# A change to a kernel

A Trainium2 kernel in Tile. Each change is traced through the code before it is run; then its result is given, and at the end why.

## The inputs

From the reference program:

~~~python
D_MODEL = 1024
BATCH = 1
SEQ = 1024
DEPTH = 1
GRID_W = 64
CTX_LEN = 256
D_MIX = D_MODEL
NA_HEADS = 8
NA_HEAD_DIM = 64
NA_WIN_H = 8
NA_WIN_W = 16
NA_W = NA_HEADS * NA_HEAD_DIM
ML_HEADS = 4
ML_QK_DIM = 64
ML_V_DIM = 128
ML_QK_W = ML_HEADS * ML_QK_DIM
ML_V_W = ML_HEADS * ML_V_DIM
ML_CHUNK = 128
ML_N_GATES = 4 * ML_HEADS
CONV_K = 5
ROPE_BASE = 10000.0
N_EXPERTS = 16
CAPACITY_FACTOR = 2
D_FF = 2816
LN_EPS = 1e-5
DEEPNORM_ALPHA = (2.0 * DEPTH) ** 0.25
DEEPNORM_BETA = (8.0 * DEPTH) ** -0.25
SPLITS = (NA_W, 2 * NA_W, 3 * NA_W, 3 * NA_W + ML_QK_W, 3 * NA_W + 2 * ML_QK_W, 3 * NA_W + 2 * ML_QK_W + ML_V_W, 3 * NA_W + 2 * ML_QK_W + 2 * ML_V_W)
D_IN = 3 * NA_W + 2 * ML_QK_W + 2 * ML_V_W + ML_N_GATES
kernel_name = "hybrid_natten_mlstm_ec_moe_dit_layer"
_drawn_inputs = setup_inputs
def setup_inputs(seed: int = 0) -> dict:
    key = jax.random.key(seed)
    ks = jax.random.split(key, 20)
    f32 = jnp.float32
    D = D_MODEL
    nrm = lambda k, shape, scale: jax.random.normal(k, shape, f32) * scale
    gate_base = np.concatenate([np.zeros(ML_HEADS), np.linspace(3.0, 6.0, ML_HEADS),
                                np.zeros(ML_HEADS), np.linspace(3.0, 6.0, ML_HEADS)]).astype(np.float32)
    return {
        "x": nrm(ks[0], (BATCH, SEQ, D), 1.0),
        "c": nrm(ks[1], (BATCH, D), 1.0),
        "ctx": nrm(ks[2], (BATCH, CTX_LEN, D), 1.0),
        "c_ctx": nrm(ks[3], (D,), 1.0),
        "w_ada": nrm(ks[4], (DEPTH, D, 6 * D), 0.5 * D ** -0.5),
        "b_ada": nrm(ks[5], (DEPTH, 6 * D), 0.02),
        "w_in": nrm(ks[6], (DEPTH, D, D_IN), D ** -0.5),
        "b_gate": jnp.asarray(gate_base)[None, :] + nrm(ks[7], (DEPTH, ML_N_GATES), 0.1),
        "conv_qk": nrm(ks[8], (DEPTH, CONV_K, 2 * ML_QK_W), CONV_K ** -0.5),
        "na_rel_bias": nrm(ks[9], (DEPTH, NA_HEADS, 2 * NA_WIN_H - 1, 2 * NA_WIN_W - 1), 0.1),
        "ml_norm_g": 1.0 + nrm(ks[10], (DEPTH, ML_V_W), 0.02),
        "w_out": nrm(ks[11], (DEPTH, D_MIX, D), DEEPNORM_BETA * D_MIX ** -0.5),
        "ln1_g": 1.0 + nrm(ks[12], (DEPTH, D), 0.02),
        "ln1_b": nrm(ks[13], (DEPTH, D), 0.02),
        "w_router": nrm(ks[14], (DEPTH, D, N_EXPERTS), D ** -0.5),
        "w_expert_gate": nrm(ks[15], (DEPTH, N_EXPERTS, D, D_FF), D ** -0.5),
        "w_expert_up": nrm(ks[16], (DEPTH, N_EXPERTS, D, D_FF), D ** -0.5),
        "w_expert_down": nrm(ks[17], (DEPTH, N_EXPERTS, D_FF, D), DEEPNORM_BETA * D_FF ** -0.5),
        "ln2_g": 1.0 + nrm(ks[18], (DEPTH, D), 0.02),
        "ln2_b": nrm(ks[19], (DEPTH, D), 0.02),
    }
def setup_inputs(seed=0):
    import zlib
    import numpy as np
    out = dict(_drawn_inputs(seed))
    spreads = {}
    factors = {'ctx': 4.282,
     'b_ada': 7.351,
     'na_rel_bias': 64.0,
     'ml_norm_g': 34.573,
     'ln1_g': 2.859,
     'ln1_b': 2.734,
     'ln2_g': 8.48,
     'ln2_b': 8.259}
    for name, (base, spread) in spreads.items():
        noise = np.random.default_rng([zlib.crc32(name.encode()), seed]).standard_normal(out[name].shape)
        drawn = base * np.exp(spread * noise) if base else spread * noise
        out[name] = jnp.asarray(drawn.astype(out[name].dtype))
    for name, factor in factors.items():
        out[name] = (out[name] * factor).astype(out[name].dtype)
    return out
~~~

## The kernel

This version passes the check below. Parts that the changes do not touch are left out, as marked.

~~~python
from contextlib import ExitStack
import numpy as np
import concourse.bass as bass
import concourse.tile as tile
from concourse import mybir
F32 = mybir.dt.float32
F32R = mybir.dt.float32r
BF16 = mybir.dt.bfloat16
I32 = mybir.dt.int32
AF = mybir.ActivationFunctionType
ALU = mybir.AluOpType
AX = mybir.AxisListType
PSUM = bass.MemoryType.PSUM
DRAM = bass.MemoryType.DRAM
D = 1024
SEQ = 1024
CTX = 256
NH = 8
MH = 4
NE = 16
# ... lines 21 to 29 left out
NKEY = {(rb, cb): ROWN[rb] * COLN[cb] for rb, cb in UNITS}
KOFF = {}
_o = 0
for _u in UNITS:
# ... lines 34 to 41 stand in the diff
    COFF[_n] = _o
    _o += 8 * _w
WTOT = _o
def _half_cols(base):
    h = np.arange(MH)[:, None] * 64
    j = np.concatenate([np.arange(16), np.arange(32, 48)])
    return (base + h + j).reshape(-1), (base + h + j + 16).reshape(-1)
def _chunk_cols():
    out = {}
    for n, base in (("qm", 1536), ("km", 1792)):
        a, b = _half_cols(base)
        out[n] = np.concatenate([a, b])
    out["vm0"] = np.concatenate([np.arange(2048, 2304), np.arange(3072, 3088)])
    out["vm1"] = np.arange(2304, 2560)
    out["va0"] = np.arange(1024, 1280)
    out["va1"] = np.arange(1280, 1536)
    out["om0"] = np.arange(2560, 2816)
# ... lines 59 to 77 left out
def _tables():
# ... lines 79 to 84 left out
    rope = np.stack([np.cos(ang), np.sin(ang)], 1).astype(f)
    p = np.arange(128)
    ident = np.eye(128, dtype=f)
# ... lines 88 to 91 left out
    cst = np.concatenate([ident, tri_f, tri_b, neg_f, neg_b], 1).astype(f)
    slots = np.tile(p.astype(f)[None, :], (128, 1))
    before = (p[None, :] < p[:, None]).astype(f)
# ... lines 95 to 98 left out
def prep(inp):
    a = {k: np.asarray(v) for k, v in inp.items()}
    def kt(m):
        return np.ascontiguousarray(m.reshape(8, 128, -1).transpose(1, 0, 2))
    cols = _chunk_cols()
    w_in = a["w_in"][0]
    wp = np.concatenate([kt(w_in[:, cols[n]]).reshape(128, -1) for n, _ in CHUNKS], 1)
# ... lines 106 to 109 left out
    tab = np.concatenate([a["na_rel_bias"][0].reshape(NH, -1), np.full((NH, 1), NEG, np.float32)], 1)
    bias = tab[:, _bias_index()]
    cc = np.stack([a["c"][0], a["c_ctx"]], 1)
    b_ada = a["b_ada"][0]
    rope, cst = _tables()
    def rows(v):
        return np.ascontiguousarray(np.broadcast_to(v[None, :], (128, v.shape[0])))
    out = {
# ... lines 118 to 124 stand in the diff
        "w_in": wp, "bias": np.ascontiguousarray(bias), "rope": rope, "cst": cst, "w_out": kt(a["w_out"][0]),
        "misc": np.ascontiguousarray(np.concatenate(
            [kt(cc).reshape(128, 16), b_ada[:2048].reshape(2, 8, 128).transpose(2, 1, 0).reshape(128, 16),
             rows(a["b_gate"][0]), a["ml_norm_g"][0].reshape(4, 128).T, conv.reshape(128, 20)], 1)),
        "b_ada2": np.ascontiguousarray(b_ada[2048:].reshape(32, 128)),
        "lnv": np.ascontiguousarray(np.stack([a[n][0] for n in ("ln1_g", "ln1_b", "ln2_g", "ln2_b")])),
        "w_router": kt(a["w_router"][0]),
# ... lines 132 to 134 left out
def f32(ap):
    return ap.bitcast(F32)
class K:
    def __init__(self, nc, tc, ctx, d, o):
        self.nc, self.tc, self.ctx, self.d, self.o = nc, tc, ctx, d, o
    def pool(self, **kw):
        return self.tc.tile_pool(reuse_waits="tile", **kw)
    def consts(self):
        nc, tc, d, ctx = self.nc, self.tc, self.d, self.ctx
        self.dram = ctx.enter_context(tc.tile_pool(name="dram", bufs=1, space=DRAM))
        self.cp = cp = ctx.enter_context(tc.tile_pool(name="cp", bufs=1))
# ... lines 146 to 148 left out
        self.b_ada = misc[:, 16:32].rearrange("p (a b) -> p a b", b=2)
        self.b_gate, self.mlg = misc[:, 32:48], misc[:, 48:52]
        self.conv = misc[:, 52:72].rearrange("p (a b) -> p a b", b=5)
        self.cst = cp.tile([128, 906], F32, name="cst")
        cst = self.cst[:, 0:640].rearrange("p (a b) -> p a b", a=5)
        self.ident = cst[:, 0, :]
        self.negm = (cst[:, 3, :], cst[:, 4, :])
        self.slots, self.before, self.tid = self.cst[:, 640:768], self.cst[:, 768:896], self.cst[:, 896:906]
# ... lines 157 to 161 left out
        self.zeros = cp.tile([128, 256], F32, name="zeros")
        nc.vector.memset(self.zeros, 0.0)
# ... lines 164 to 167 left out
        dr = self.dram
        self.AQ = [dr.tile([2, 128, SEQ], F32, name=f"AQ{p}") for p in range(4)]
        self.AK = [dr.tile([2, 128, SEQ + CTX], F32, name=f"AK{p}") for p in range(4)]
# ... lines 171 to 178 stand in the diff
        self.H2 = dr.tile([SEQ, D], F32, name="H2")
        self.ACC = dr.tile([SEQ, D], F32, name="ACC")
        self.AFF = cp.tile([128, 8, NE], F32, name="AFF")
        self.MIX = dr.tile([2, D, SEQ], F32, name="MIX")
    def consts_late(self):
        self.nc.sync.dma_start(self.cst, self.d["cst"])
# ... lines 185 to 191 stand in the diff
        self.up = es.enter_context(self.pool(name="up", bufs=1))
        self.wp = es.enter_context(self.pool(name="wp", bufs=2))
        self.ev = es.enter_context(self.pool(name="ev", bufs=2))
        self.mg = es.enter_context(self.pool(name="mg", bufs=1))
        self.pa = es.enter_context(self.pool(name="pa", bufs=3, space=PSUM))
        self.pm = es.enter_context(self.pool(name="pm", bufs=1, space=PSUM))
# ... lines 198 to 206 stand in the diff
            ahead += cost
            while ahead > 0:
                next(fill)
                next(fill)
                ahead -= 2.1
        cs.close()
        with self.pool(name="mp", bufs=1) as self.mp:
            for _ in self.mlstm():
                next(fill, None)
            for _ in fill:
                pass
        es.close()
    def bank(self, tag):
        return self.pm.tile([128, 512], F32, name=f"ps_{tag}", tag=tag)
    def start(self):
        nc, d, cv, up = self.nc, self.d, self.cv, self.up
        sc = up.tile([128, 8, 2], F32, name="sc")
        nc.scalar.activation(sc, self.cc, AF.Silu)
        mod = up.tile([128, 8, 2, 2], F32, name="mod")
        nc.vector.tensor_scalar(self.b_ada[:, :, 1], self.b_ada[:, :, 1], 1.0, None, op0=ALU.add)
        self.W = {}
        for n in ("km", "qm"):
            self.W[n] = [self.wp.tile([128, 8, 272], F32R, name=x) for x in ("wH", "wL")]
        banks = {("km", 0): [self.pa.tile([128, 512], F32, name="ps_in", tag="a") for _ in range(3)],
                 ("km", 1): [self.bank(t) for t in "sn"], ("qm", 0): [self.bank(t) for t in "kx"]}
        groups = [(n, m, 512 * i, 256 if i == 2 else 512, ps) for (n, m), bs in banks.items() for i, ps in enumerate(bs)]
# ... lines 233 to 244 stand in the diff
                o = COFF[n] + 256 * k
                nc.sync.dma_start(ws[k][:, i, :256], d["w_in"][:, o:o + 256])
        def ada(k):
            if k % 2:
                for i in range(2):
                    for c in range(2):
# ... lines 251 to 276 stand in the diff
                ms = slice(128 * m, 128 * m + 128)
# ... lines 278 to 313 stand in the diff
        width = dict(CHUNKS)
        pend = []
        todo = iter([(n, q) for n in order[1:] for q in range(4)])
        st = {}
        def load():
            n, q = next(todo, (None, 0))
            if n:
                w = width[n]
                o = COFF[n] + 2 * q * w
                t = st[n, q] = self.wp.tile([128, 2, 272], F32, name="ws", bufs=3)
                nc.gpsimd.dma_start(t[:, :, :w], d["w_in"][:, o:o + 2 * w].rearrange("p (k w) -> p k w", k=2))
        def convert(n, q):
            if q == 0:
                self.W[n] = [self.wp.tile([128, 8, 272], F32R, name=x) for x in ("wH", "wL")]
            H, L = self.W[n]
            s, w, t = slice(2 * q, 2 * q + 2), width[n], st.pop((n, q))
# ... lines 330 to 339 left out
        for _ in range(3):
            load()
        for ci, n in enumerate(order):
            nxt = order[ci + 1] if ci + 1 < len(order) else None
            if n == "qm":
                pieces = [("c", 1, t0, 512, hh) for t0 in (0, 512) for hh in range(2)]
            elif n[0] == "p":
                pieces = [("c", m, t0, 512, hh) for m in range(2) for t0 in (0, 512) for hh in range(2)]
                pieces.append(("c", 1, 1024, 256, None))
            else:
                pieces = [("t", t, 0, width[n], None) for t in range(8 if n[:2] == "om" else 10)]
            if n == "qm":
                ps = self.pa.tile([128, 512], F32, name="ps_in", tag="a")
                H, L = self.W["km"]
                for k in range(8):
                    for i, (a, b) in enumerate(((H, self.uH), (L, self.uH), (H, self.uL))):
                        nc.tensor.matmul(ps[:, :256], a[:, k, 128:256], b[:, k, SEQ:], start=(k == 0 and i == 0),
                                         stop=(k == 7 and i == 2))
                pend.append(lambda ps=ps: self.take_xp("km", 1, SEQ, CTX, ps))
                yield
# ... lines 360 to 366 stand in the diff
                H, L = self.W[n]
                ks = range(8) if hh is None else range(4 * hh, 4 * hh + 4)
                for k in ks:
                    for i in range(3):
                        if kind == "c":
                            a, b = ((H, self.uH), (L, self.uH), (H, self.uL))[i]
                            l, r = a[:, k, 128 * m:128 * m + 128], b[:, k, t0:t0 + w]
                        else:
                            a, b = ((self.uH, H), (self.uH, L), (self.uL, H))[i]
                            l, r = a[:, k, 128 * m:128 * m + 128], b[:, k, :w]
                        nc.tensor.matmul(ps[:, :w], l, r, start=(k == 0 and i == 0), stop=(k == 7 and i == 2))
                yield
                while pend:
                    pend.pop()()
                if hh in (None, 1):
                    pend.append(lambda a=(n, kind, m, t0, w, ps): self.evac(*a))
# ... lines 383 to 389 left out
    def evac(self, n, kind, m, t0, w, ps):
        nc, ev = self.nc, self.ev
        if n == "qm":
            self.take_xp(n, m, t0, w, ps)
        elif n[0] == "p":
            p = int(n[1])
            e = ev.tile([128, 2, 512], F32R, name="ev")
            if m == 0:
                src = ps.rearrange("p (r b c) -> p r b c", r=8, b=4)
                hv, lv = (e[:, i].rearrange("p (b r c) -> p r b c", r=8, b=4) for i in range(2))
                nc.scalar.copy(hv, src)
                nc.vector.tensor_sub(lv, src, f32(hv))
                dst = self.AQ[p]
            else:
                nc.scalar.copy(e[:, 0, :w], ps[:, :w])
                nc.vector.tensor_sub(e[:, 1, :w], ps[:, :w], f32(e[:, 0, :w]))
                dst = self.AK[p]
            nc.sync.dma_start(dst.rearrange("s p t -> p s t")[:, :, t0:t0 + w], f32(e[:, :, :w]))
        else:
            c = int(n[2])
            ts = slice(128 * m, 128 * m + 128)
# ... lines 411 to 418 stand in the diff
            nh = 256 // hw
            e = ev.tile([128, 2, 512], F32R, name="ev")
            v = e[:, 0].rearrange("p (h s c) -> p h s c", h=nh, s=2)
            pv = ps[:, :256].rearrange("p (h c) -> p h c", h=nh)
            nc.scalar.copy(v[:, :, 0, :], pv)
# ... lines 424 to 429 stand in the diff
                nc.sync.dma_start(self.MV[c][ts], f32(v.rearrange("p h s c -> p h (s c)")))
    def gather_vals(self, c):
        for cb in range(4):
# ... lines 433 to 435 left out
    def take_xp(self, n, m, t0, w, ps):
        nc = self.nc
        if t0 == 0:
            x = self.xp[n, m] = self.cv.tile([128, SEQ + CTX + 8], F32, name="xp", tag="xp", bufs=4)
            for a, b in ((0, 2), (SEQ + 2, SEQ + 6), (SEQ + CTX + 6, SEQ + CTX + 8)):
                nc.gpsimd.memset(x[:, a:b], 0.0)
        x = self.xp[n, m]
        off = t0 + 2 if t0 < SEQ else t0 + 6
        nc.scalar.copy(x[:, off:off + w], ps[:, :w])
# ... lines 445 to 544 stand in the diff
            v = cols(dst)
            nc.vector.tensor_copy(v[:, 0, 2:10, :], G[:, 0:8, base:base + 4])
            nc.vector.tensor_copy(v[:, 0, 0:2, :], G[:, 8:10, base:base + 4])
            nc.vector.tensor_copy(v[:, 1, 2:10, :], G[:, 7::-1, base + 8:base + 12])
            nc.vector.tensor_copy(v[:, 1, 0:2, :], G[:, 9:7:-1, base + 8:base + 12])
        nc.vector.scalar_tensor_tensor(LF, FG, -1.0, FG, op0=ALU.mult, op1=ALU.max)
        nc.scalar.activation(LF, LF, AF.Exp, scale=-1.0)
        nc.scalar.activation(LF, LF, AF.Ln, bias=1.0)
        nc.vector.scalar_tensor_tensor(LF, FG, 0.0, LF, op0=ALU.min, op1=ALU.subtract)
        yield 2.0
        lH, lL = (self.mg.tile([128, 128], F32R, name=x) for x in ("lH", "lL"))
        nc.scalar.copy(lH, LF)
        nc.vector.tensor_sub(lL, LF, f32(lH))
        yield 0.3
        yield 0.0
        pc = self.bank("s")
        for dr in range(2):
            s = slice(64 * dr, 64 * dr + 64)
            nc.tensor.matmul(pc[:, s], self.tri[dr], lH[:, s], start=True, stop=False)
# ... lines 564 to 570 stand in the diff
        nc.vector.tensor_sub(AP, IG, BC)
        yield 0.3
# ... lines 573 to 580 stand in the diff
        am = self.mg.tile([128, 1], F32, name="am")
        nc.vector.tensor_copy(am[0:64], MX[0:64, 127:128])
        nc.vector.tensor_copy(am[64:128], MX[64:128, 0:1])
        yield 0.9
        yield 0.0
# ... lines 586 to 592 stand in the diff
        nc.vector.memset(ML, 0.0)
        vi, vl, va, vb = cols(MI), cols(ML), cols(AM), cols(BL)
        for j in range(10):
            nc.vector.tensor_max(vl[:, :, j, :], vi[:, :, j, :], va[:, :, j, :])
            if j < 9:
                nc.vector.tensor_add(vi[:, :, j + 1, :], vb[:, :, j, :], vl[:, :, j, :])
# ... lines 599 to 605 stand in the diff
        nc.vector.tensor_sub(self.WT, AP, ML)
        nc.vector.tensor_sub(self.INT, MI, MT)
        nc.vector.tensor_add(self.FL, BC, MT)
# ... lines 609 to 612 left out
        yield 1.0
    def mlstm(self):
# ... lines 615 to 618 left out
        nc.vector.tensor_copy(vH[:, :, 129:130], self.zeros[:, 0:10, None])
        nc.vector.tensor_copy(vL[:, :, 128:130], self.zeros[:, 0:20].rearrange("p (a b) -> p a b", b=2))
        X = {}
# ... lines 622 to 627 left out
        def load(h, part):
            src = self.MV[h // 2][:, h % 2, :].rearrange("(t p) (s c) -> p t s c", p=128, s=2)
            def vals(ts):
# ... lines 631 to 637 stand in the diff
                rows(k[0], 0, 0)
                rows(k[0], 1, 0)
            elif part == 7:
                rows(X["k2"][1], 0, 1)
                rows(X["k2"][1], 1, 1)
                vals(slice(3, 5))
            elif part == 8:
                vals(slice(2, 6, 3))
# ... lines 646 to 652 stand in the diff
            kt = X["kt"] = mp.tile([128, 10, 64], F32, name="mkt")
            nc.gpsimd.dma_start(kt, self.KTOK[:, 64 * h:64 * h + 64].rearrange("(t p) c -> p t c", p=128))
        def weigh(h, b):
            n = 2 if b < 4 else 1
            w32 = mp.tile([128, 2, 2, 64], F32, name="kw32")
            kt = X["kt"]
            for dr in range(2):
                t = tidx(dr, 2 * b)
                src = kt[:, t:t + n] if dr == 0 else kt[:, t:t - n:-1]
                w = colr(self.WT, h)[:, dr, 2 * b:2 * b + n]
                nc.gpsimd.tensor_tensor(w32[:, dr, :n], src, w[:, :, None].to_broadcast([128, n, 64]), op=ALU.mult)
            H = mp.tile([128, 2, 2, 2, 64], F32R, name="kwH", bufs=2)
            L = mp.tile([128, 2, 2, 2, 64], F32R, name="kwL", bufs=2)
            for i in range(2):
                nc.gpsimd.tensor_copy(H[:, :, :n, i, :], w32[:, :, :n])
            for i in range(2):
                nc.gpsimd.tensor_sub(L[:, :, :n, i, :], w32[:, :, :n], f32(H[:, :, :n, i, :]))
# ... lines 670 to 682 left out
        def scores_el(h, b):
# ... lines 684 to 692 left out
            H = mp.tile([128, 4, 128], F32R, name="mpH", bufs=2)
            L = mp.tile([128, 4, 128], F32R, name="mpL", bufs=2)
# ... lines 695 to 697 left out
        def step_pe(h, j):
            if j >= 2:
                q = X["q"][0]
                H, L = X["P", (j - 2) // 2]
# ... lines 702 to 727 left out
        def step_el(h, j):
# ... lines 729 to 755 left out
            if j >= 2:
# ... lines 757 to 761 left out
                hs = X["hs"]
                for dr in range(2):
                    t = tidx(dr, j)
                    if j < 6:
                        nc.scalar.activation(hs[:, t, :], x[:, dr, 0:128], AF.Copy, scale=r[:, dr])
                    else:
                        nc.vector.scalar_tensor_tensor(hs[:, t, :], x[:, dr, 0:128], r[:, dr], hs[:, t, :],
                                                       op0=ALU.mult, op1=ALU.add)
                        nc.vector.bn_stats(X["st"][:, t, :], hs[:, t, :])
        def tail(h, hs):
            sg = mp.tile([128, 8, 128], F32, name="msg")
            nc.gpsimd.dma_start(sg, self.SG[:, 128 * h:128 * h + 128].rearrange("(t p) c -> p t c", p=128))
            st = X.pop("st")
# ... lines 775 to 777 left out
            yield
            rs = mp.tile([128, 2, 8], F32, name="mrs")
            nc.gpsimd.tensor_add(rs[:, 0], mv[:, :, 1], self.eps.to_broadcast([128, 8]))
# ... lines 781 to 789 stand in the diff
                pt = self.bank("sn"[g])
                for i in range(4):
                    nc.tensor.transpose(pt[:, 128 * i:128 * i + 128], hs[:, 4 * g + i, :], self.ident)
                e = self.ev.tile([128, 2, 512], F32R, name="ev")
                nc.scalar.copy(e[:, 0], pt)
                nc.vector.tensor_sub(e[:, 1], pt, f32(e[:, 0]))
                nc.sync.dma_start(self.MIX[:, 512 + 128 * h:640 + 128 * h, 512 * g:512 * g + 512].rearrange(
                    "s p t -> p s t"), f32(e))
        rest = iter(())
        load_kt(0)
        for i in range(6, 10):
            load(0, i)
        for _ in range(4):
            yield
        for h in range(MH):
            hs = mp.tile([128, 8, 128], F32, name="mhs", bufs=2)
# ... lines 806 to 838 left out
            rest = tail(h, hs)
            next(rest)
        for _ in rest:
            yield
            yield
    def phase_att(self):
# ... lines 845 to 850 left out
        pt = es.enter_context(self.pool(name="pt", bufs=3, space=PSUM))
# ... lines 852 to 854 left out
        heads, vals, bias = {}, {}, {}
        def load_head(h):
            p, s = divmod(h, 2)
            rows = slice(64 * s, 64 * s + 64)
# ... lines 859 to 867 left out
        def load_vals(h, rb):
            hs = slice(128 * (h % 4), 128 * (h % 4) + 128)
# ... lines 870 to 941 left out
        def st_d(n):
# ... lines 943 to 945 left out
            for j in range(2):
                P = Pt[n][j]
# ... lines 948 to 956 left out
        def st_e(n):
            h, rb, cp = seq[n]
            tls, tc_ = T.pop(n)
            H = aw.tile([128, 10, 128], F32R, name="aPH")
            L = aw.tile([128, 10, 128], F32R, name="aPL")
# ... lines 962 to 971 left out
        def st_f(n):
            h, rb, cp = seq[n]
            H, L = PT.pop(n)
# ... lines 975 to 1072 left out
    def load_rows(self, i):
# ... lines 1074 to 1076 left out
        if i == 5:
            self.wr = rp.tile([128, 8, NE], F32, name="wr")
            self.nc.sync.dma_start(self.wr, d["w_router"])
            return
        pool, name, src = ((o, "AB", d["lnv"][1:2, :]), (o, "G2", self.ADA[:, 2 * D:3 * D]),
# ... lines 1082 to 1084 left out
    def mix_rows(self):
        nc, rp = self.nc, self.rp
        tmp = rp.tile([128, D], F32, name="tmp", tag="R0")
# ... lines 1088 to 1090 left out
    def load_out(self, kk):
# ... lines 1092 to 1094 left out
        ws = self.stage.tile([128, 2, D], F32, name="wo_st", tag="st")
# ... lines 1096 to 1099 left out
    def phase_tail(self, nexp=NE, final=True):
# ... lines 1101 to 1112 left out
        tiles = []
# ... lines 1114 to 1127 left out
        def load_to(n):
            while pos[0] < min(n, len(tiles)):
                i, kind, hh, src, kt, w = tiles[pos[0]]
# ... lines 1131 to 1134 left out
        def conv_to(n, eng=None):
            while pos[1] < min(n, len(tiles)):
                load_to(pos[1] + 4)
                i, kind, hh, src, kt, w = tiles[pos[1]]
                t = staged.pop(pos[1])
                pool = ring[pos[1] % 8]
                H = pool.tile([128, kt, w], F32R, name="weH", tag="weH")
                L = pool.tile([128, kt, w], F32R, name="weL", tag="weL")
# ... lines 1143 to 1153 left out
        G2, B2, AG, AB, g2, wr = self.G2, self.B2, self.AG, self.AB, self.g2, self.wr
# ... lines 1155 to 1175 left out
        def conv_out(k):
            ws = self.wo[k // 2][:, k % 2, :]
# ... lines 1178 to 1219 left out
        def transposed(t):
            h, hT[t] = hT[t], ow.tile([128, 8, 128], F32, name="hT", bufs=1)
            for i in range(2):
                pt = self.pT.tile([128, 4, 128], F32, name="ps_ht", tag="t")
# ... lines 1224 to 1246 left out
        def row_of(t):
            pt = self.pY.tile([128, 512], F32, name="ps_r", tag="y")
# ... lines 1249 to 1253 left out
        def rank(t, e):
# ... lines 1255 to 1257 left out
            junk = rp.tile([128, 128], BF16, name="junk")
# ... lines 1259 to 1340 left out
        X = {0: self.tokens_of(info[0][2], mx)}
        conv_to(8)
        def mm_gu(i, kind, x):
# ... lines 1344 to 1347 left out
            for k in range(8):
                H, L = conv[i, kind, k // 4] if s < 5 else conv[i, kind, 0]
# ... lines 1350 to 1360 left out
        def trans(i, hh):
            n = 4 if steps[i][1] < 5 else 2
            pt = self.pT.tile([128, 4, 128], F32, name="ps_hT", tag="t")
# ... lines 1364 to 1370 left out
        def down(i, h, py):
            e, s = steps[i]
            n = 4 if s < 5 else 2
            for k in range(n):
                H, L = conv[i, "d", k // 2]
# ... lines 1376 to 1438 left out
    def topk_pieces(self, wk):
# ... lines 1440 to 1442 left out
        def load():
            for i in range(2):
                pt = self.pT.tile([128, 512], F32, name="ps_r", tag="t")
                for k in range(4):
                    nc.tensor.transpose(pt[:NE, 128 * k:128 * k + 128], self.AFF[:, 4 * i + k, :], self.ident)
                nc.scalar.copy(wk[0][:, 512 * i:512 * i + 512], pt[:NE])
# ... lines 1449 to 1457 left out
        def back():
            pt = self.pT.tile([128, 8, NE], F32, name="ps_r", tag="t")
# ... lines 1460 to 1469 left out
    def index_of(self, e, oh, mx, last=False):
# ... lines 1471 to 1491 left out
    def tokens_of(self, xe, mx):
# ... lines 1493 to 1495 left out
        for i in range(2):
            pt = self.pT.tile([128, 4, 128], F32, name="ps_xe", tag="t")
# ... lines 1498 to 1521 left out
        junk = rp.tile([128, D], BF16, name="junk", tag="oh")
# ... lines 1523 to 1578 left out
~~~

## The check

Each version is built for the chip and then run in the instruction-level simulator with its race detector on. The run must end, and the outputs must be finite and agree with the reference within bounds. A version can fail by a data race, a semaphore race, a deadlock, NaN or inf, wrong values, a read of memory that it has not written, or a refusal by the build. The simulator fills memory that was never written with NaN and refuses most reads of bytes that still belong to an earlier tile. Tile gives a tile its slot at its first write; tiles of one tag take their slots in the order in which the code first writes them, while other ready work may be reordered; a deadlock over slots is found when the kernel is built.

## Change 1, to the kernel above

~~~diff
--- before.py
+++ after.py
@@ -34,8 +34,8 @@
     KOFF[_u] = _o
     _o += NKEY[_u]
 NKT = _o
-CHUNKS = [("km", 256), ("qm", 256), ("vm0", 272), ("vm1", 256), ("om0", 256), ("om1", 256),
-          ("va0", 256), ("va1", 256), ("p0", 256), ("p1", 256), ("p2", 256), ("p3", 256)]
+CHUNKS = [("km", 256), ("qm", 256), ("vm0", 272), ("vm1", 256), ("va0", 256), ("om0", 256),
+          ("om1", 256), ("va1", 256), ("p0", 256), ("p1", 256), ("p2", 256), ("p3", 256)]
 COFF = {}
 _o = 0
 for _n, _w in CHUNKS:
@@ -118,7 +118,7 @@
         "xcT": kt(np.concatenate([a["x"][0], a["ctx"][0]], 0).T), "x": a["x"][0],
         "crow": np.ascontiguousarray(np.stack([a["c"][0], a["c_ctx"]])[None]),
         "w_ada1": np.ascontiguousarray(a["w_ada"][0][:, :2048].reshape(8, 128, 2, 4, 2, 128)[:, :, :, :, 0].transpose(
-            1, 3, 0, 2, 4)).reshape(128, 4, 8, 256),
+            1, 3, 2, 0, 4)).reshape(128, 4, 2, 1024),
         "w_ada3": np.ascontiguousarray(a["w_ada"][0][:, :2048].reshape(1024, 2, 4, 2, 128)[:, :, :, 1].transpose(
             3, 2, 1, 0)),
         "w_ada2": np.ascontiguousarray(a["w_ada"][0][:, 2048:].T),
@@ -171,8 +171,8 @@
         self.AV = [dr.tile([SEQ + CTX, 512], F32, name=f"AV{p}") for p in range(2)]
         self.AVC = [[dr.tile([16 * COLN[cb], 512], F32, name=f"AVC{p}{cb}") for cb in range(4)] for p in range(2)]
         self.MV = [dr.tile([SEQ + CTX, 2, 256], F32, name=f"MV{p}") for p in range(2)]
-        self.MQ = dr.tile([MH, 2, 2, 32, SEQ], F32, name="MQ")
-        self.MK = dr.tile([MH, 2, 2, 32, SEQ], F32, name="MK")
+        self.MQ = dr.tile([2, 2, MH * 32, SEQ], F32, name="MQ")
+        self.MK = dr.tile([2, 2, MH * 32, SEQ], F32, name="MK")
         self.KTOK = dr.tile([SEQ + CTX, 256], F32, name="KTOK")
         self.SG = dr.tile([SEQ, 512], F32, name="SG")
         self.ADA = dr.tile([1, 4 * D], F32, name="ADA")
@@ -185,7 +185,6 @@
         self.G = self.mg.tile([128, 10, 16], F32, name="G")
         self.trir = self.mg.tile([128, 2, 128], F32R, name="trir")
         self.tri = (self.trir[:, 0, :], self.trir[:, 1, :])
-        self.nc.vector.tensor_copy(self.trir, self.cst[:, 128:384].rearrange("p (a b) -> p a b", a=2))
     def phase_front(self):
         nc, tc, d = self.nc, self.tc, self.d
         es = ExitStack()
@@ -198,9 +197,10 @@
         es.enter_context(tc.manual_schedule())
         self.uH = self.up.tile([128, 8, SEQ + CTX], F32R, name="uH")
         self.uL = self.up.tile([128, 8, SEQ + CTX], F32R, name="uL")
+        with self.pool(name="sv", bufs=1) as self.cv:
+            banks = self.start()
         cs = ExitStack()
         self.cv = cs.enter_context(self.pool(name="cv", bufs=1))
-        banks = self.start()
         fill = self.fills()
         ahead = 0.0
         for cost in self.conv_steps(banks):
@@ -233,12 +233,11 @@
         pad = self.bank("y")
         wa, u, ws = {}, {}, {}
         def load(k):
-            wa[k] = cv.tile([128, 2, D], F32, name="wa", tag="w8", bufs=2)
-            if k % 2:
-                nc.sync.dma_start(wa[k], d["w_ada3"][:, k // 2])
-            else:
-                nc.sync.dma_start(wa[k].rearrange("p a b -> p (a b)"), d["w_ada1"][:, k // 2].rearrange("p t c -> p (t c)"))
-            u[k] = cv.tile([128, SEQ + CTX + 8], F32, name="u32", tag="xp", bufs=4)
+            wa[k] = cv.tile([128, 2, D], F32, name="wa", bufs=3)
+            src = d["w_ada3" if k % 2 else "w_ada1"][:, k // 2]
+            for i in (range(2) if k == 0 else (slice(0, 2),)):
+                nc.sync.dma_start(wa[k][:, i], src[:, i])
+            u[k] = cv.tile([128, SEQ + CTX], F32, name="u32", bufs=4)
             nc.sync.dma_start(u[k][:, :SEQ + CTX], d["xcT"][:, k, :])
             ws[k] = self.wp.tile([128, 2, 272], F32, name="ws", bufs=3)
             for i, n in enumerate(("km", "qm")):
@@ -251,26 +250,28 @@
                         nc.vector.tensor_tensor_reduce(junk, wa[k][:, i], rows[c], 1.0, self.b_ada[:, k, i:i + 1],
                                                        ALU.mult, ALU.add, mod[:, k, i, c:c + 1])
                 return
-            w = wa[k].rearrange("p a b -> p (a b)").rearrange("p (t c) -> p t c", t=8)
+            w = wa[k].rearrange("p i (t c) -> p i t c", t=8)
             for i in range(2):
                 for t in range(8):
-                    nc.tensor.matmul(pad[:, 4 * k + 2 * i:4 * k + 2 * i + 2], w[:, t, 128 * i:128 * i + 128],
-                                     sc[:, t, :], start=(t == 0), stop=(t == 7))
+                    nc.tensor.matmul(pad[:, 4 * k + 2 * i:4 * k + 2 * i + 2], w[:, i, t, :], sc[:, t, :],
+                                     start=(t == 0), stop=(t == 7))
         def ada_b(k):
             if k % 2 == 0:
                 nc.vector.tensor_tensor(mod[:, k], pad[:, 4 * k:4 * k + 4].rearrange("p (a c) -> p a c", a=2),
                                         self.b_ada[:, k, :, None].to_broadcast([128, 2, 2]), op=ALU.add)
-        def split(k):
-            v = u[k]
+        def split_w(k):
             for i, n in enumerate(("km", "qm")):
                 H, L = self.W[n]
                 nc.scalar.copy(H[:, k, :256], ws[k][:, i, :256])
-                nc.vector.tensor_sub(L[:, k, :256], ws[k][:, i, :256], f32(H[:, k, :256]))
+                nc.gpsimd.tensor_sub(L[:, k, :256], ws[k][:, i, :256], f32(H[:, k, :256]))
+        def split(k):
+            v = u[k]
             for c, (a, b) in enumerate(((0, SEQ), (SEQ, SEQ + CTX))):
                 nc.vector.tensor_scalar(v[:, a:b], v[:, a:b], mod[:, k, 1, c:c + 1], mod[:, k, 0, c:c + 1],
                                         op0=ALU.mult, op1=ALU.add)
             nc.scalar.copy(self.uH[:, k, :], v[:, :SEQ + CTX])
-            nc.vector.tensor_sub(self.uL[:, k, :], v[:, :SEQ + CTX], f32(self.uH[:, k, :]))
+        def split_l(k):
+            nc.vector.tensor_sub(self.uL[:, k, :], u[k][:, :SEQ + CTX], f32(self.uH[:, k, :]))
         def mm(k):
             for n, m, t0, w, ps in groups:
                 H, L = self.W[n]
@@ -278,36 +279,42 @@
                 for i, (a, b) in enumerate(((H, self.uH), (L, self.uH), (H, self.uL))):
                     nc.tensor.matmul(ps[:, :w], a[:, k, ms], b[:, k, t0:t0 + w], start=(k == 0 and i == 0),
                                      stop=(k == 7 and i == 2))
-        rows = [cv.tile([128, D], F32, name="scr"), cv.tile([128, D], F32, name="scx", tag="ro", bufs=3)]
-        junk = cv.tile([128, D], F32, name="junk", tag="ro", bufs=3)
+        rows = [cv.tile([128, D], F32, name="scr"), cv.tile([128, D], F32, name="scx")]
+        junk = cv.tile([128, D], F32, name="junk")
         load(0)
         for c in range(2):
             nc.sync.dma_start(rows[c], d["crow"][:, c].to_broadcast([128, D]))
             nc.scalar.activation(rows[c], rows[c], AF.Silu)
         load(1)
         load(2)
-        self.scr = rows[0]
         self.ada_r = self.mg.tile([128, 32], F32, name="ada_r")
+        split_w(0)
         ada(0)
         ada_b(0)
         split(0)
+        split_w(1)
         ada(1)
+        split_l(0)
         split(1)
         for k in range(8):
             mm(k)
+            if k % 2 == 0 and k + 2 < 8:
+                ada(k + 2)
             if k + 3 < 8:
                 load(k + 3)
-            if k == 0:
+            if k == 4:
                 self.consts_late()
-            if k % 2 == 0 and k + 2 < 8:
-                ada(k + 2)
-                ada_b(k + 2)
+            if k + 2 < 8:
+                split_w(k + 2)
+                if k % 2:
+                    ada(k + 2)
+                else:
+                    ada_b(k + 2)
+            if k + 1 < 8:
+                split_l(k + 1)
+            if k + 2 < 8:
                 split(k + 2)
-                ada(k + 3)
-                split(k + 3)
         return banks
-    def ada_row(self, n, w):
-        self.nc.vector.tensor_tensor_reduce(w, w, self.scr, 1.0, 0.0, ALU.mult, ALU.add, self.ada_r[:, n:n + 1])
     def fills(self):
         nc, d = self.nc, self.d
         order = ["qm"] + [n for n, _ in CHUNKS if n not in ("km", "qm")]
@@ -360,7 +367,7 @@
                 yield
             if n in ("p1", "p2"):
                 self.gather_vals(int(n[1]) - 1)
-            at = [min(2 + q, len(pieces) - 1) for q in range(4)]
+            at = [q if n == "qm" else 2 + q for q in range(4)]
             for pi, (kind, m, t0, w, hh) in enumerate(pieces):
                 if hh in (None, 0):
                     ps = self.pa.tile([128, 512], F32, name="ps_in", tag="a")
@@ -411,8 +418,7 @@
             if n[:2] == "om":
                 s = ev.tile([128, 256], F32, name="evs")
                 nc.scalar.activation(s, ps[:, :256], AF.Exp, scale=-1.0)
-                nc.vector.tensor_scalar(s, s, 1.0, None, op0=ALU.add)
-                nc.vector.reciprocal(s, s)
+                nc.scalar.activation(s, s, AF.Copy, bias=1.0)
                 nc.sync.dma_start(self.SG[ts, 256 * c:256 * c + 256], s)
                 return
             hw = 64 if n[:2] == "va" else 128
@@ -424,6 +430,7 @@
             nc.vector.tensor_sub(v[:, :, 1, :], pv, f32(v[:, :, 0, :]))
             if w > 256:
                 nc.vector.tensor_tensor(self.G[:, m, :], ps[:, 256:272], self.b_gate, op=ALU.add)
+                self.g_done += 1
             if n[:2] == "va":
                 nc.sync.dma_start(self.AV[c][ts], f32(e[:, 0]))
             else:
@@ -445,100 +452,138 @@
     def conv_steps(self, banks):
         nc, cv, d = self.nc, self.cv, self.d
         self.xp = {}
+        self.g_done = 0
         for n, m in (("km", 0), ("km", 1), ("qm", 0)):
             for i, ps in enumerate(banks[n, m]):
                 self.take_xp(n, m, 512 * i, 256 if i == 2 else 512, ps)
-        rope = cv.tile([128, 2, SEQ], F32, name="rope", tag="w8", bufs=2)
-        nc.gpsimd.dma_start(rope, d["rope"])
-        yield 1
+        rope = cv.tile([128, 2, SEQ], F32, name="rope")
+        nc.sync.dma_start(rope, d["rope"])
+        rows = self.ada_rows()
+        next(rows)
+        self.tri_cast()
+        sides = []
+        def side():
+            c = next(rows, 0.0)
+            for g in list(sides):
+                r = next(g, None)
+                if r is None:
+                    sides.remove(g)
+                else:
+                    c += r
+            return c
         def conv(n, m, out):
             ti = m + (0 if n == "qm" else 2)
             cw = self.conv[:, ti, :]
             x = self.xp[n, m]
-            y = cv.tile([128, SEQ + CTX], F32, name="y", bufs=2)
+            y = cv.tile([128, SEQ + CTX], F32, name="y", bufs=3)
             out.append(y)
-            for o, w, i0 in [(0, SEQ, 0)] + ([] if n == "qm" else [(SEQ, CTX, SEQ + 4)]):
+            parts = [(0, SEQ, 0)] + ([] if n == "qm" else [(SEQ, CTX, SEQ + 4)])
+            for o, w, i0 in parts:
                 nc.scalar.activation(y[:, o:o + w], x[:, i0:i0 + w], AF.Copy, scale=cw[:, 0:1])
+            for o, w, i0 in parts:
                 for j in range(1, 5):
                     nc.vector.scalar_tensor_tensor(y[:, o:o + w], x[:, i0 + j:i0 + j + w], cw[:, j:j + 1], y[:, o:o + w],
                                                    op0=ALU.mult, op1=ALU.add)
                     yield 1.2 if w == SEQ else 0.4
+                    if w == SEQ:
+                        yield side()
             e = SEQ if n == "qm" else SEQ + CTX
             nc.scalar.activation(y[:, :e], y[:, :e], AF.Silu)
-        def ro():
-            return cv.tile([128, SEQ], F32, name="ro", bufs=3)
+        def ktok(o1, o2, y1, y2):
+            for t in range(10):
+                kt = self.ev.tile([128, 256], F32, name="evs")
+                pt = self.bank("n" if t % 2 else "s")
+                for i, (o, y) in enumerate(((o1, y1), (o2, y2))):
+                    src = o[:, 128 * t:128 * t + 128] if t < 8 else y[:, 128 * t:128 * t + 128]
+                    nc.tensor.transpose(pt[:, 128 * i:128 * i + 128], src, self.ident)
+                yield 0.0
+                nc.scalar.copy(kt.rearrange("p (h i c) -> p i h c", h=4, i=2),
+                               pt[:, :256].rearrange("p (i h c) -> p i h c", h=4, i=2))
+                nc.sync.dma_start(self.KTOK[128 * t:128 * t + 128, :], kt)
+                yield 0.0
         cos, sin = rope[:, 0, :], rope[:, 1, :]
+        gates = None
         for n in ("km", "qm"):
             ys = []
             for m in range(2):
                 yield from conv(n, m, ys)
+                if gates is None and self.g_done == 10:
+                    gates = self.gates()
+                    sides.append(gates)
+            yield side()
             y1, y2 = ys
-            o1, o2, t = ro(), ro(), ro()
+            o1, t = (cv.tile([128, SEQ], F32, name="ro", bufs=2) for _ in range(2))
+            nc.vector.tensor_mul(o1, y1[:, :SEQ], cos)
             nc.gpsimd.tensor_mul(t, y2[:, :SEQ], sin)
-            nc.vector.tensor_mul(o1, y1[:, :SEQ], cos)
+            nc.gpsimd.tensor_mul(y2[:, :SEQ], y2[:, :SEQ], cos)
             yield 1.2
-            nc.vector.tensor_mul(o2, y1[:, :SEQ], sin)
+            nc.vector.tensor_mul(y1[:, :SEQ], y1[:, :SEQ], sin)
             yield 1.2
+            yield side()
             nc.vector.tensor_sub(o1, o1, t)
-            nc.gpsimd.tensor_mul(t, y2[:, :SEQ], cos)
             yield 1.2
-            nc.vector.tensor_add(o2, o2, t)
+            yield side()
+            nc.vector.tensor_add(y1[:, :SEQ], y1[:, :SEQ], y2[:, :SEQ])
             yield 1.2
             s, dst = (0.125, self.MQ) if n == "qm" else (1.0, self.MK)
-            for i, o in enumerate((o1, o2)):
+            for i, o in enumerate((o1, y1)):
                 for h2 in range(2):
                     sl = slice(512 * h2, 512 * h2 + 512)
                     e = cv.tile([128, 2, 644], F32R, name="re", tag="xp", bufs=4)[:, :, :512]
                     nc.scalar.activation(e[:, 0], o[:, sl], AF.Copy, scale=s)
                     nc.vector.scalar_tensor_tensor(e[:, 1], o[:, sl], s, f32(e[:, 0]), op0=ALU.mult, op1=ALU.subtract)
-                    for h in range(MH):
-                        nc.sync.dma_start(dst[h, :, i, :, sl].rearrange("s c t -> c s t"), f32(e[32 * h:32 * h + 32]))
-                    yield 1.0
+                    nc.sync.dma_start(dst[:, i, :, sl].rearrange("s c t -> c s t"), f32(e))
+                    yield 0.7
+                    yield side()
             if n == "km":
-                for t in range(10):
-                    kt = self.ev.tile([128, 256], F32, name="evs")
-                    pt = self.bank("n" if t % 2 else "s")
-                    for i, (o, y) in enumerate(((o1, y1), (o2, y2))):
-                        src = o[:, 128 * t:128 * t + 128] if t < 8 else y[:, 128 * t:128 * t + 128]
-                        nc.tensor.transpose(pt[:, 128 * i:128 * i + 128], src, self.ident)
-                    nc.scalar.copy(kt.rearrange("p (h i c) -> p i h c", h=4, i=2),
-                                   pt[:, :256].rearrange("p (i h c) -> p i h c", h=4, i=2))
-                    nc.sync.dma_start(self.KTOK[128 * t:128 * t + 128, :], kt)
-                    yield 0.6
+                sides.append(ktok(o1, y1, y1, y2))
+        while self.g_done < 10:
+            yield 1.3
+        if gates is None:
+            sides.append(self.gates())
+        while True:
+            c = side()
+            if not c and not sides:
+                break
+            yield c
+    def tri_cast(self):
+        self.nc.vector.tensor_copy(self.trir, self.cst[:, 128:384].rearrange("p (a b) -> p a b", a=2))
+    def ada_rows(self):
+        nc, d, cv = self.nc, self.d, self.cv
+        scr = cv.tile([128, D], F32, name="scr")
+        nc.sync.dma_start(scr, d["crow"][:, 0].to_broadcast([128, D]))
         ws = {}
-        def rest(n):
-            ws[n] = cv.tile([128, 2, D], F32, name="wa2", tag="w8", bufs=2)
-            nc.gpsimd.dma_start(ws[n], d["w_ada2"][256 * n:256 * n + 256].rearrange("(i p) k -> p i k", p=128))
-        rest(0)
-        gates = self.gates()
-        for n in range(16):
-            if n + 1 < 16:
-                rest(n + 1)
+        def load(n):
+            if n < 32:
+                ws[n] = cv.tile([128, D], F32, name="wr", bufs=2)
+                nc.sync.dma_start(ws[n], d["w_ada2"][128 * n:128 * n + 128])
+        load(0)
+        load(1)
+        nc.scalar.activation(scr, scr, AF.Silu)
+        yield
+        for n in range(32):
             w = ws.pop(n)
-            for i in range(2):
-                self.ada_row(2 * n + i, w[:, i])
-                yield 1.3
-                yield next(gates, 0.0)
+            nc.vector.tensor_tensor_reduce(w, w, scr, 1.0, 0.0, ALU.mult, ALU.add, self.ada_r[:, n:n + 1])
+            yield 1.3
+            load(n + 2)
+        yield 0.01
         pt = self.bank("k")
         nc.tensor.transpose(pt[:32, :128], self.ada_r, self.ident)
         row = self.mg.tile([32, 128], F32, name="ada_row")
         nc.sync.dma_start(row, d["b_ada2"])
+        yield 0.01
         nc.vector.scalar_tensor_tensor(row, pt[:32, :128], self.tid[:32, 9:10], row, op0=ALU.add, op1=ALU.add)
         nc.sync.dma_start(self.ADA.rearrange("o (n p) -> (o n) p", p=128), row)
-        for c in gates:
-            yield c
     def gates(self):
         nc = self.nc
-        tmp = [self.cv.tile([128, 10, 128], F32, name="gt", tag="xp", bufs=4) for _ in range(2)]
-        tmp = [t[:, i, :] for t in tmp for i in range(10)]
-        def t(name):
-            return tmp.pop()
+        tmp = self.cv.tile([128, 8, 128], F32, name="gt", tag="xp", bufs=4)
+        IG, LF, FG, BC, BL, ML, MP, MT = (tmp[:, i, :] for i in range(8))
+        MX, AM, MI = IG, LF, FG
         def keep(name):
             return self.mg.tile([128, 128], F32, name=name)
         def cols(ap):
             return ap.rearrange("p (d j h) -> p d j h", d=2, h=4)
         G = self.G
-        IG, LF, FG = t("IG"), t("LF"), t("FG")
         nc.vector.memset(IG, 0.0)
         nc.vector.memset(FG, 80.0)
         for dst, base in ((IG, 0), (FG, 4)):
@@ -564,7 +609,6 @@
             nc.tensor.matmul(pc[:, s], self.tri[dr], lL[:, s], start=False, stop=True)
         nc.tensor.matmul(pc[:, 128:256], self.ones_r, lH, start=True, stop=False)
         nc.tensor.matmul(pc[:, 128:256], self.ones_r, lL, start=False, stop=True)
-        BC, BL = t("BC"), t("BL")
         nc.scalar.copy(BC, pc[:, 0:128])
         nc.scalar.copy(BL, pc[:, 128:256])
         self.AP = AP = keep("AP")
@@ -573,8 +617,7 @@
         yield 0.0
         pa = self.bank("n")
         nc.tensor.transpose(pa[:, :128], AP, self.ident)
-        z, MX = t("gz"), t("MX")
-        nc.vector.memset(z, 0.0)
+        z = self.zeros[:, 0:128]
         nc.vector.tensor_tensor_scan(MX[0:64], z[0:64], pa[0:64, :128], NEG, op0=ALU.add, op1=ALU.max)
         nc.vector.tensor_tensor_scan(MX[64:128, ::-1], z[64:128], pa[64:128, 127::-1], NEG, op0=ALU.add,
                                      op1=ALU.max)
@@ -586,7 +629,6 @@
         pm = self.bank("s")
         nc.tensor.transpose(pm[:, 0:128], am.to_broadcast([128, 128]), self.ident)
         nc.tensor.transpose(pm[:, 128:256], MX, self.ident)
-        AM, MI, ML, MP = t("AM"), t("MI"), t("ML"), t("MP")
         nc.scalar.copy(AM, pm[:, 0:128])
         nc.scalar.copy(MP, pm[:, 128:256])
         nc.vector.memset(MI, 0.0)
@@ -599,7 +641,6 @@
             if j % 3 == 2:
                 yield 0.8
         self.SP, self.WT, self.INT, self.FL, self.NM = (keep(n) for n in ("SP", "WT", "INT", "FL", "NM"))
-        MT = t("MT")
         nc.vector.tensor_max(MT, MI, MP)
         nc.vector.tensor_scalar(self.NM, MT, -1.0, None, op0=ALU.mult)
         nc.vector.tensor_sub(self.SP, MI, ML)
@@ -631,7 +672,7 @@
                 for i in range(2):
                     nc.sync.dma_start(f32(v[:, ts, i, 0:128]), src[:, ts, i])
             def rows(t, i, b):
-                nc.sync.dma_start(f32(t[64 * i:64 * i + 64]), self.MK[h, b].rearrange("a c t -> (a c) t"))
+                nc.sync.dma_start(f32(t[64 * i:64 * i + 64]), self.MK[b, :, 32 * h:32 * h + 32, :])
             if part == 6:
                 vals(slice(8, 10))
                 k = X["k2"] = [mp.tile([128, SEQ], F32R, name=x) for x in ("mkH", "mkL")]
@@ -646,7 +687,7 @@
                 vals(slice(1, 7, 5))
             else:
                 q = mp.tile([128, SEQ], F32R, name="mq")
-                nc.sync.dma_start(f32(q), self.MQ[h].rearrange("s a c t -> (s a c) t"))
+                nc.sync.dma_start(f32(q), self.MQ[:, :, 32 * h:32 * h + 32, :].rearrange("s a c t -> (s a) c t"))
                 vals(slice(0, 8, 7))
                 X["q"] = (q, *X["k2"])
         def load_kt(h):
@@ -781,9 +822,9 @@
             nc.gpsimd.tensor_tensor(rs[:, 1], rs[:, 0], self.mhalf.to_broadcast([128, 8]), op=ALU.pow)
             nc.gpsimd.tensor_sub(hs, hs, mv[:, :, 0:1].to_broadcast([128, 8, 128]))
             nc.gpsimd.tensor_mul(hs, hs, rs[:, 1, :, None].to_broadcast([128, 8, 128]))
-            nc.gpsimd.tensor_mul(hs, hs, sg)
             yield
             yield
+            nc.vector.tensor_tensor(hs, hs, sg, op=ALU.divide)
             yield
             for g in range(2):
                 yield
~~~

### Trace

1. Hunks in order.
 - `CHUNKS`: va0 moves ahead of om0 and om1.
 - `w_ada1`: host layout becomes (128,4,2,1024).
 - `MQ`/`MK`: DRAM shape becomes [2,2,128,SEQ].
 - `consts_late`: the `trir` cast moves to `tri_cast`.
 - `phase_front`: `start` runs in its own pool `sv`, then `cv` opens.
 - `start`: tags `wa`, `u32`, `scr`, `scx`, `junk`; `split` is divided, and one subtraction moves to gpsimd.
 - `fills`: `at` changes.
 - `evac`: the `om` path drops the reciprocal; `g_done` is counted.
 - `conv_steps`: `side()` interleaves `ada_rows`, `gates` and `ktok`; `y` bufs 2 to 3, `ro` bufs 3 to 2.
 - `gates`: one [128,8,128] tile in tag `xp`, with aliases.
 - `mlstm`: loads from the new MK/MQ layout; `tail` divides by `sg`.

2. `w_ada1`: after `[:, :, :, :, 0]` the dims are (t 8, p 128, i 2, k/2 4, 128). Transpose (1,3,2,0,4) gives (p, k/2, i, t, 128), and the reader uses `w[:, i, t, :]`, 128 wide. `w_ada3` is (128,4,2,1024), so `src[:, i]` fits both. The layouts agree.

3. MQ/MK: the write `dst[:, i, :, sl]` takes partition 32h+c of `e`, split half s. The read `MK[b, :, 32*h:32*h+32, :]` is (a, c, t), which is 2·32·1024 elements for 64 rows of 1024, in the order of the old `(a c)`. MQ gives 4·32 rows for 128. Element order matches. Whether the builder takes a [2,32,1024] source for a [64,1024] target is not shown; no fault is rested on it.

4. Does `at` lose a conversion? For qm there are 4 pieces and `at` is 0,1,2,3; the others have at least 8 pieces and `at` is 2..5. The first convert for vm0 needs km's `wH` slot. km's last read is the extra 256-column group, issued before piece 0. Closed.

5. Pool change: `cv` holds xp 4·5152=20608, rope 8192, y 3·5120=15360, ro 8192, scr 4096, wr 8192: 64640 bytes. The old sum was w8 16384 + xp 20608 + scr 4096 + ro 12288 + y 10240 = 63616. Growth is 1024 bytes. `sv` holds 24576+20480+12288=57344, less than `cv`. Other live tiles: up 81920+192, wp 34816+6528, ev 10240, mg about 6432, printed cp about 5.5 KB. With `cv` that is about 210,200 of about 208 KiB. Some constants are left out, so the total cannot be completed; nothing printed overflows.

6. Gates aliases: `MX = IG` is written after `AP = IG - BC`. `AM = LF` is written after `lH` and `lL` took LF. `MI = FG` is zeroed after FG's last printed read. The eight slices match the eight names. `z` is zeros of the needed width. The values hold.

7. Can `gates` and `ktok` clash over banks s and n? By the printed yields, vm0's tenth evacuation comes at fill call 18, the ninth pair, once cost exceeds 16.8. Conv km m=0 costs 4·2.5+4·0.4=11.6, m=1 brings 23.2. So on that count gates begin after km m=1. On that count sides then give gates steps 1..7 before `ktok` is appended. On that count step 8 writes bank s and copies it out before `ktok` step 1 in the same `side()`. No overlap on that count, though lines 383-389 could add yields.

8. The `xp` tag: the km `re` tiles use the two slots left by km while qm's two stay live. The older code also had four `re` tiles while two slots were held, so a free slot is taken, not a fixed rotation. Each `re` tile is released by its own already issued DMA. Closed.

9. The `y` tag: who reads km's y tiles, and when? `sides.append(ktok(o1, y1, y1, y2))` only creates the generator. It reads `y1` as `o` for t<8, then `y1[:, 128t..]` and `y2[:, 128t..]` for t=8,9. Each tile takes two calls: call 2t+1 transposes, call 2t+2 copies. t=8 is call 17, t=9 call 19.

10. qm conv, m=0: its `y` is the third y tile and takes the third slot. Its loop has one part and j=1..4, each with `yield side()`: four sides. `ktok` has done calls 1..4, so only t=0 and t=1 are transposed and copied.

11. qm conv, m=1: `y = cv.tile(..., name="y", bufs=3)` is the fourth y tile, and its first write is `nc.scalar.activation(y[:, o:o + w], ...)`. The slots hold km y1, km y2 and qm y(0). qm y(0) is needed by the later rope. km y1 and y2 are read up to t=9, call 19, none of it issued yet. No slot is free.

12. Could the wait resolve itself? The front runs under `tc.manual_schedule()`, so code order is taken as issue order. ACT sits at the activation until transpose t=9 is done. Bank s for t=4 needs `nc.scalar.copy(kt...)` of t=2, call 6, behind that activation on ACT. Under the manual schedule ScalarE's instructions keep code order, so the copy cannot overtake. The cycle is: activation waits for release of km y; release waits for transposes t=8,9; those wait for banks freed by ACT copies; those sit behind the activation.

13. Did the old code have this? It ran the ten-tile KTOK loop to the end, inside `if n == "km"`, before qm's conv began. Both km y tiles were released by issued reads, and two slots sufficed. The third slot now covers one of the two extra live tiles.

14. `ro` repeats it. qm needs `o1` and `t` with bufs=2, while km's `o1` is read until t=7, call 15. At qm rope only 9 sides have passed. The gpsimd write of `t` would wait, DVE's `tensor_sub(o1, o1, t)` behind it, then ACT's `re` activation, ahead of the copy of t=5 (call 12).

15. Remaining places: `SG` holds 1+exp(-x) and `tail` divides by it, the same value. `tri_cast` runs after `cst` is loaded at k==4 and before gates read `tri`. Row sums visit the same 32 blocks. Fill calls come to roughly 82 of the 98 that the printed yields give, so `next(fill)` is not exhausted.

16. Weighing: the y-slot cycle depends on no timing, since `ktok` can have at most 4 of 20 calls done at that write. It comes before the `ro` case and any DMA shape question in `mlstm`. The reservation is that the scheduler might move ready `ktok` work ahead despite manual scheduling. The forecast is a deadlock over the `y` slots, found at build.

Verdict before the run: it deadlocks (chance of passing: 13 in 100).

### Result

The version deadlocked.

~~~text
DeadlockException: Deadlock detected!
Tile y_1381 (needed by I-1382, InstActivation from kernel.py::482) is waiting for a slot of tag 'y' (without tag= or offset=, a tile's tag is its name) of pool 'cv' (bufs=3); all of that tag's slots are held by y_1197, y_560, y_713.
Tile ps_in_1465 (needed by I-1466, InstMatmult from kernel.py::384) is waiting for a slot of tag 'a' of pool 'pa' (bufs=3); all of that tag's slots are held by ps_in_1346, ps_in_1384, ps_in_1435.
If the tiles on a line above must be live at the same time, raise bufs= for their tag or give some of them another tag.
  line 1615, in kernel: with tile.TileContext(nc) as tc:
~~~

## Trying a fix

Steps 9 to 12 found this fault: y_1381 is qm's second y tile, y_560 and y_713 are km's, and y_1197 is qm's first. ps_in_1465 waits as a consequence. The repair must issue every `ktok` read before that write, which also covers step 14's `ro` case.

~~~diff
--- before.py
+++ after.py
@@ -507,4 +507,6 @@
             ys = []
             for m in range(2):
+                if n == "qm" and m == 1:
+                    yield from kt_steps
                 yield from conv(n, m, ys)
                 if gates is None and self.g_done == 10:
@@ -537,5 +539,6 @@
                     yield side()
             if n == "km":
-                sides.append(ktok(o1, y1, y1, y2))
+                kt_steps = ktok(o1, y1, y1, y2)
+                sides.append(kt_steps)
         while self.g_done < 10:
             yield 1.3
~~~

All remaining `ktok` calls run before qm's second convolution, so km's y tiles and its `ro` tile are released by earlier code. The yields cost 0.0, so the fill count stays, and no tile grows. By step 7's count the printed gates calls that take banks s and n come before `ktok` or in the same side before it. What remains is the unfinished space total and a later fault in `mlstm` that this one hid; a pass is likely. Chance of passing: 82 in 100.

The patched version was refused by the build.

~~~text
DOES NOT COMPILE: (TensorTensor: I-3582)Source Kernel "kernel:"File "kernel.py",line 830 [INTERNAL_ERROR] [NCC_IXCG966] Instruction engine check failed (DVE)
 6# 0x00005600D896859B in bin/walrus_driver
[cut]
~~~

### A second try, on top of the first

The first try's cause held: the deadlock is gone, and another fault of the change, which it hid, now shows. The build refuses a `TensorTensor`, I-3582, at line 830 with NCC_IXCG966, an engine check that failed for DVE; the rest of the message is cut. The last hunk header puts `nc.vector.tensor_tensor(hs, hs, sg, op=ALU.divide)` at line 827, and the first patch added three lines above it, so it is line 830. The operands are ordinary float32 tiles, which leaves the two-tensor divide as what DVE does not take. The change brought that line in when `evac` stopped inverting `SG`. The repair must still divide by 1+exp(-x), through operations the build accepted before: `reciprocal` and `tensor_mul`. Putting them in `tail` keeps the `evac` change. No other printed line divides.

~~~diff
--- before.py
+++ after.py
@@ -828,5 +828,6 @@
             yield
             yield
-            nc.vector.tensor_tensor(hs, hs, sg, op=ALU.divide)
+            nc.vector.reciprocal(sg, sg)
+            nc.vector.tensor_mul(hs, hs, sg)
             yield
             for g in range(2):
~~~

The reciprocal followed by a product gives what the older kernel computed, now on the loaded copy `sg`, which only `tail` uses in the printed lines. Both forms were already used on DVE, so the engine check should pass. No tile and no yield is added, and Tile orders the in-place write after the load. What remains is a later refusal, or a wrong value in the parts that no run has yet reached; a pass is likely. Chance of passing: 88 in 100.

The patched version passed the check.

The passed check confirms both causes: the drain lets the first try reach code generation, and replacing the divide removes the refusal. The patch cures both faults, but was not run on a chip. It gives up the spreading of the last 16 of `ktok`'s 20 calls over the rest of qm's work and the closing loop, and the saving of a reciprocal, which moves from `evac` to `tail`. The first try's bank order leans on step 7, which leaves room for left-out yields. The `ro` cure was not tested alone.

## Why change 1 failed

Two rules decide the case. A tile gets its slot at its first write, as the stated check says, and holds it until its last access, which for km's two y tiles is a `ktok` read; the deadlock message names them among the holders. A reader that the code issues after the write waiting for that slot cannot free it when, as here, it waits for work that the manual schedule queues behind that write on its engine. Before the change, the KTOK loop ran to its end before qm's convolution, so two slots sufficed.

The second rule is that DVE must have a form of the instruction. The build's engine check refused the `TensorTensor` divide of `hs` by `sg`, and accepted `reciprocal` followed by `tensor_mul` on the same tiles. The algebra was sound, but equal values do not make an operation available. Before the change, `evac` inverted with `nc.vector.reciprocal(s, s)` and `tail` only multiplied, so no such instruction was built. The deadlock was found while the instructions were being ordered, before code generation, and so hid this refusal.

On a chip. The build stops while the instructions are being ordered, so no program exists and nothing reaches a chip.

The trace in hindsight. The forecast was right, and by the right cause: steps 9 to 11 decided it, and the message's holders and claimant agree with them. Step 12 closes the cycle through "Bank s for t=4 needs `nc.scalar.copy(kt...)` of t=2"; the message names no `ps_s` tile, and the printed stop on TensorE is tag `a` of pool `pa`, likely reached first. Step 14's `ro` cycle was never met by itself; the drain removes it as well. Step 15 looked only at the value of the divide by `sg` and missed that DVE has to accept the operation; the first try's run showed the refusal. The patched version keeps the MK/MQ layout and the sizes of the `cv` tags, so its pass settles the doubts left open in steps 3 and 5. Steps 5 and 7 lean on left-out lines.

To carry over. When a block that reads pool tiles is turned into a generator run piecemeal, count how many of its calls are done at each later first write of the same tag, and compare the tiles still to be read with `bufs`. Under manual scheduling, also follow what queues behind the waiting write. When a change swaps one operation for another of equal value, check also that the engine has it: a deadlock found earlier can hide the refusal.
